# A change to a kernel

A Trainium2 kernel in Tile. Each change is traced through the code before it is run; then its result is given, and at the end why.

## The inputs

From the reference program:

~~~python
D_MODEL = 2048
BATCH = 1
SEQ = 256
DEPTH = 2
N_MIXERS = 2
GLA_HEADS = 4
GLA_DK = D_MODEL // 2
GLA_DV = D_MODEL
GLA_DK_HEAD = GLA_DK // GLA_HEADS
GLA_DV_HEAD = GLA_DV // GLA_HEADS
GLA_RANK = 16
GLA_TAU = 16.0
GLA_CHUNK = 64
FOX_HEADS = 16
FOX_HEAD_DIM = D_MODEL // FOX_HEADS
FOX_Q_BLOCK = 128
D_FF = 5632
CONV_WIDTH = 3
NORM_EPS = 1e-6
MOD_SCALE = 0.1
kernel_name = "hybrid_gla_fox_convffn_adaln"
_drawn_inputs = setup_inputs
def setup_inputs(seed: int = 0) -> dict:
    key = jax.random.key(seed)
    ks = jax.random.split(key, 24)
    n_gla = (DEPTH + 1) // 2
    n_fox = DEPTH // 2
    f32 = jnp.float32
    def w(k, shape, fan_in, scale=1.0):
        return (scale * fan_in ** -0.5) * jax.random.normal(k, shape, f32)
    def gain(k, shape):
        return 1.0 + 0.05 * jax.random.normal(k, shape, f32)
    gla_in = 2 * GLA_DK + 2 * GLA_DV + GLA_RANK
    fox_in = 4 * D_MODEL + FOX_HEADS
    return {
        "x": jax.random.normal(ks[0], (BATCH, SEQ, D_MODEL), f32),
        "c": jax.random.normal(ks[1], (BATCH, D_MODEL), f32),
        "w_mod": w(ks[2], (DEPTH, D_MODEL, 6 * D_MODEL), D_MODEL, MOD_SCALE),
        "b_mod": 0.02 * jax.random.normal(ks[3], (DEPTH, 6 * D_MODEL), f32),
        "norm_mix": gain(ks[4], (DEPTH, D_MODEL)),
        "norm_ffn": gain(ks[5], (DEPTH, D_MODEL)),
        "gla_w_in": w(ks[6], (n_gla, D_MODEL, gla_in), D_MODEL),
        "gla_w_gate": w(ks[7], (n_gla, GLA_RANK, GLA_DK), GLA_RANK),
        "gla_b_gate": 0.1 * jax.random.normal(ks[8], (n_gla, GLA_DK), f32),
        "gla_norm": gain(ks[9], (n_gla, GLA_DV)),
        "gla_w_out": w(ks[10], (n_gla, GLA_DV, D_MODEL), GLA_DV),
        "fox_w_in": w(ks[11], (n_fox, D_MODEL, fox_in), D_MODEL),
        "fox_b_f": 3.0 + 0.5 * jax.random.normal(ks[12], (n_fox, FOX_HEADS), f32),
        "fox_q_norm": gain(ks[13], (n_fox, FOX_HEAD_DIM)),
        "fox_k_norm": gain(ks[14], (n_fox, FOX_HEAD_DIM)),
        "fox_w_out": w(ks[15], (n_fox, D_MODEL, D_MODEL), D_MODEL),
        "ffn_w_up": w(ks[16], (DEPTH, D_MODEL, 2 * D_FF), D_MODEL),
        "ffn_conv_w": w(ks[17], (DEPTH, CONV_WIDTH, 2 * D_FF), CONV_WIDTH),
        "ffn_conv_b": 0.02 * jax.random.normal(ks[18], (DEPTH, 2 * D_FF), f32),
        "ffn_w_down": w(ks[19], (DEPTH, D_FF, D_MODEL), D_FF),
        "norm_final": gain(ks[20], (D_MODEL,)),
    }
def setup_inputs(seed=0):
    import zlib
    import numpy as np
    out = dict(_drawn_inputs(seed))
    spreads = {}
    factors = {'fox_q_norm': 8.0, 'fox_k_norm': 8.0, 'ffn_conv_b': 3.043}
    for name, (base, spread) in spreads.items():
        noise = np.random.default_rng([zlib.crc32(name.encode()), seed]).standard_normal(out[name].shape)
        drawn = base * np.exp(spread * noise) if base else spread * noise
        out[name] = __import__('jax').numpy.asarray(drawn.astype(out[name].dtype))
    for name, factor in factors.items():
        out[name] = (out[name] * factor).astype(out[name].dtype)
    return out
~~~

## The kernel

This version passes the check below. Parts that the changes do not touch are left out, as marked.

~~~python
from collections import deque
from contextlib import ExitStack
import concourse.bass as bass
import concourse.tile as tile
from concourse import mybir
from concourse.masks import make_identity
from concourse._compat import with_exitstack
F32 = mybir.dt.float32
F32R = mybir.dt.float32r
BF16 = mybir.dt.bfloat16
I32 = mybir.dt.int32
AF = mybir.ActivationFunctionType
ALU = mybir.AluOpType
AX = mybir.AxisListType
PSUM = bass.MemoryType.PSUM
P = 128
D = 2048
T = 256
TT = T // P
KT = D // P
DFF = 5632
FT = DFF // P
EPS = 1e-6
RANK = 16
CH = 64
GH = 4
FH = 16
SECT = {"sh_m": 0, "sc_m": 1, "g_m": 2, "sh_f": 3, "sc_f": 4, "g_f": 5}
# ... lines 29 to 38 left out
HEAD = 4
# ... lines 40 to 44 left out
TAIL = 3
# ... lines 46 to 50 left out
PS = (6, 2)
# ... lines 52 to 83 left out
):
    nc = tc.nc
    const = ctx.enter_context(tc.tile_pool(name="const", bufs=1))
    ring = ctx.enter_context(tc.tile_pool(name="ring", bufs=RING))
    big = ctx.enter_context(tc.tile_pool(name="big", bufs=NBIG))
    accp = ctx.enter_context(tc.tile_pool(name="accp", bufs=2))
    split = ctx.enter_context(tc.tile_pool(name="split", bufs=AHEAD + 1))
    tmp = ctx.enter_context(tc.tile_pool(name="tmp", bufs=2))
    dram = ctx.enter_context(tc.tile_pool(name="dram", bufs=1, space=bass.MemoryType.DRAM))
    psA = ctx.enter_context(tc.tile_pool(name="psA", bufs=PS[0], space=PSUM))
    psM = ctx.enter_context(tc.tile_pool(name="psM", bufs=PS[1], space=PSUM)) if PS[1] else psA
    cnt = [0]
    order = {"v": None, "c": None, "f": None, "w": None, "t": None}
    def nm(s):
        cnt[0] += 1
        return f"{s}_{cnt[0]}"
    def bigt(shape, s="big"):
        return big.tile(shape, F32, tag="s8", name=nm(s))
    def ringt(shape, s="w"):
        return ring.tile(shape, F32, tag="w", name=nm(s))
    def t2(s="t2"):
        return tmp.tile([P, 512], F32, tag="t2", bufs=T2, name=nm(s))
    def t23(s="t2"):
        return t2(s).rearrange("p (j t) -> p j t", j=2)
    def t1(s="t1"):
        return tmp.tile([P, T], F32, tag="t1", bufs=T1, name=nm(s))
    def split_pair(n_, moving):
        o1, o2 = (0, 0) if moving else HELD
        hi = split.tile([P, WCOLS], F32R, tag="wh", name=nm("wh"))[:, o1:o1 + n_]
        lo = split.tile([P, WCOLS], F32R, tag="wl", name=nm("wl"))[:, o2:o2 + n_]
        return hi, lo
    def split_w(src, moving, after=None):
        n_ = src.shape[-1]
# ... lines 117 to 127 left out
    def misc():
        return psM.tile([P, 512], F32, tag="m" if PS[1] else "a", name=nm("pm"))
    ident = const.tile([P, P], F32, name="ident")
# ... lines 131 to 136 left out
    onesD = const.tile([P, P], F32, name="onesD")
# ... lines 138 to 140 left out
    epsc = const.tile([P, 1], F32, name="epsc")
# ... lines 142 to 157 left out
    for key, src, cnt_r in (
        ("nmix", norm_mix.rearrange("l (r p) -> (l r) p", p=P), 2 * KT),
        ("nffn", norm_ffn.rearrange("l (r p) -> (l r) p", p=P), 2 * KT),
        ("nfin", norm_final.rearrange("(r p) -> r p", p=P), KT),
        ("gnorm", gla_norm.rearrange("l (r p) -> (l r) p", p=P), KT),
        ("qn", fox_q_norm, 1),
# ... lines 164 to 178 left out
    nc.scalar.activation(cth, craw, AF.Tanh, scale=0.5)
# ... lines 180 to 188 left out
    for hh in range(2):
        brows.append(ringt([P, P], "brow"))
        nc.scalar.dma_start(out=brows[hh][:96, :], in_=b_mod[hh].rearrange("(r p) -> r p", p=P))
    def turn_rows():
        pv = misc()
        nc.tensor.transpose(pv[:, :nrows], rows[:nrows, :], ident[:nrows, :nrows])
        nc.vector.tensor_copy(out=vec[:, :nrows], in_=pv[:, :nrows])
        nc.vector.tensor_scalar_mul(vec[:, r0["qn"]:r0["qn"] + 1], vec[:, r0["qn"]:r0["qn"] + 1], float(P) ** -0.5)
        pb = misc()
        for hh in range(2):
            nc.tensor.transpose(pb[:, hh * 96:(hh + 1) * 96], brows[hh][:96, :], ident[:96, :96])
        nc.vector.tensor_copy(out=bm, in_=pb[:, :192])
    R88 = 2 * FT
    cw = const.tile([P, 8, R88], F32, name="cw")
    def load_conv():
        cr = ringt([P, 8, P], "crow")
        nc.sync.dma_start(out=cr[:R88, 0:6, :], in_=ffn_conv_w.rearrange("l t (r p) -> r (l t) p", p=P))
        nc.sync.dma_start(out=cr[:R88, 6:8, :], in_=ffn_conv_b.rearrange("l (r p) -> r l p", p=P))
        def turn(j0):
            def f():
                pc = misc()
                with tc.issue_after(order["mm"]):
                    for j in range(4):
                        nc.tensor.transpose(pc[:, j * R88:(j + 1) * R88], cr[:R88, j0 + j, :], ident[:R88, :R88])
                nc.vector.tensor_copy(out=cw[:, j0:j0 + 4, :], in_=pc[:, :4 * R88].rearrange("p (j r) -> p j r", j=4))
            return f
        side.extend([lambda: None] * 9 + [turn(0), lambda: None, turn(4)])
    bfc = const.tile([FH, 1], F32, name="bfc")
    mod = const.tile([P, 12, KT], F32, name="mod")
# ... lines 218 to 224 stand in the diff
            if startup["left"] > 0 and startup["last"] is not None:
                startup["left"] -= 1
                es.enter_context(tc.issue_after(startup["last"]))
            startup["last"] = nc.sync.dma_start(out=out, in_=in_).ins
    def mod_tasks(l, key, f0=0, fn=D, wide=False, defer=False, turn=False):
        s = SECT[key]
        width = fn // -(-fn // 1024)
        per = 1
        while 2 * per * width <= (2048 if wide else 1024):
            per *= 2
        def chunk(c0, kt, st):
            def load():
                st[kt] = bigt([P, per, width], "wm") if wide else ringt([P, per, width], "wm")
                src = w_mod[l, kt * P:(kt + per) * P, s * D + c0:s * D + c0 + width]
                sync_load(st[kt], src.rearrange("(k p) m -> p k m", p=P))
            def f():
                wt = st.pop(kt)
                last = kt + per == KT
                for j in range(per):
                    k = kt + j
                    col = cT[:, k:k + 1]
                    if k == 0:
                        st["a"] = accp.tile([P, 1024], F32, tag="acc", name=nm("acc"))[:, :width]
                        nc.vector.tensor_scalar(out=st["a"], in0=wt[:, j, :], scalar1=col, scalar2=None, op0=ALU.mult)
                    else:
                        nc.vector.scalar_tensor_tensor(out=st["a"], in0=wt[:, j, :], scalar=col, in1=st["a"],
                                                       op0=ALU.mult, op1=ALU.add)
                if last and defer:
                    deferred.append(finish)
                elif last:
                    if not turn:
                        st["r"] = tmp.tile([P, 32], F32, tag="red32", name=nm("red"))
                        for q0 in range(0, width, 512):
                            qn = min(512, width - q0)
                            tq = t2("mt")[:, :qn]
# ... lines 260 to 263 left out
            def finish():
                m0, mn = c0 // P, width // P
                if defer:
                    pt = psA.tile([P, 512], F32, tag="a", name=nm("pt"))
# ... lines 268 to 273 left out
                else:
                    pt = misc()
                    nc.tensor.matmul(pt[:, :4 * mn], quad, st["r"][:, :4 * mn], start=True, stop=True)
                for q0 in range(0, mn if turn else 0, 4):
                    pt = misc()
# ... lines 279 to 286 left out
                dst = mod[:, l * 6 + s, m0:m0 + mn]
# ... lines 288 to 291 left out
            def into(dst, red, m0, mn, b0):
                if defer or turn:
                    nc.vector.tensor_tensor(out=dst, in0=red[:, :mn], in1=bm[:, b0:b0 + mn], op=ALU.add)
                else:
                    pt = red
# ... lines 297 to 308 left out
        for c0 in range(f0, f0 + fn, width):
# ... lines 310 to 318 left out
    side = deque()
# ... lines 320 to 360 left out
    def drain_side():
        while side:
            side.popleft()()
# ... lines 364 to 389 left out
    xT = const.tile([P, KT, T], F32, name="xT")
    def fetch_x():
        xs = [bigt([P, D], "xtok") for _ in range(TT)]
        for tt in range(TT):
            nc.sync.dma_start(out=xs[tt], in_=x[0, tt * P:(tt + 1) * P, :])
        return xs
    def load_x(xs, between):
        for m in range(0, KT, 2):
            px = misc()
            for j in range(2):
                for tt in range(TT):
                    order["x"] = nc.tensor.transpose(px[:, j * T + tt * P:j * T + (tt + 1) * P],
                                                     xs[tt][:, (m + j) * P:(m + j + 1) * P], ident).ins
            nc.scalar.copy(out=xT[:, m:m + 2, :], in_=px.rearrange("p (j t) -> p j t", j=2))
            stat(m)
        half_sum()
        with tc.issue_after(between()):
            token_sum(ss["t"][:, 0, :], True, True)
    ss = {}
    def stat(m, end=False):
        if m == 0:
            ss["t"] = tmp.tile([P, 2, T], F32, tag="ss", bufs=1, name=nm("ss"))
            nc.scalar.activation(ss["t"], xT[:, 0:2, :], AF.Square)
            return
        sq = t23("sq")
        order["a"] = nc.scalar.activation(sq, xT[:, m:m + 2, :], AF.Square).ins
        if end and m == KT // 2:
            warm = tmp.tile([P, 1], F32, tag="warm", bufs=1, name=nm("warm"))
            nc.scalar.activation(warm, sq[:, 0, 0:1], AF.Abs_reciprocal_sqrt, bias=epsc)
        nc.vector.tensor_tensor(out=ss["t"], in0=ss["t"], in1=sq, op=ALU.add)
    def last_stat(m):
        sq = t2("sq")[:, :T]
        order["a"] = nc.scalar.activation(sq, xT[:, m, :], AF.Square).ins
# ... lines 423 to 445 stand in the diff
        nc.vector.tensor_tensor(out=ss["t"][:, 0, :], in0=ss["t"][:, 0, :], in1=ss["t"][:, 1, :], op=ALU.add)
# ... lines 447 to 459 stand in the diff
        nc.gpsimd.tensor_scalar(out=v, in0=src, scalar1=scale, scalar2=EPS, op0=ALU.mult, op1=ALU.add)
        def rest():
            with tc.issue_after(order["c"]):
                nc.scalar.activation(q, v, AF.Abs_reciprocal_sqrt)
            nc.gpsimd.tensor_tensor(out=t, in0=v, in1=q, op=ALU.mult)
            nc.gpsimd.tensor_tensor(out=t, in0=t, in1=q, op=ALU.mult)
            nc.gpsimd.tensor_scalar(out=t, in0=t, scalar1=-0.5, scalar2=1.5, op0=ALU.mult, op1=ALU.add)
            nc.gpsimd.tensor_tensor(out=q, in0=t, in1=q, op=ALU.mult)
        return rest
    def token_rstd(q, n_):
        root_step(q, ss["p"][:, :n_], t1("ra")[:, :n_])
    def root_step(q, src, t):
        order["r"] = nc.scalar.activation(q, src, AF.Abs_reciprocal_sqrt, bias=epsc).ins
        refine(q, src, t)
    def refine(q, src, t):
        nc.vector.scalar_tensor_tensor(out=t, in0=src, scalar=EPS, in1=q, op0=ALU.add, op1=ALU.mult)
        nc.vector.scalar_tensor_tensor(out=t, in0=t, scalar=-0.5, in1=q, op0=ALU.mult, op1=ALU.mult)
        return nc.vector.scalar_tensor_tensor(out=q, in0=t, scalar=1.5, in1=q, op0=ALU.add, op1=ALU.mult).ins
    def lazy(make, nk, ahead, block=None):
        made = []
        def get(k, ahead=ahead):
            top = nk - 1 if block is None else min(b for b in (*block, nk) if b > k) - 1
            while len(made) <= min(k + ahead, top):
                made.append(make(len(made)))
            return made[k]
        return get
    def make_h(l, kind):
        rb = tmp.tile([P, T + 48], F32, tag="rb", bufs=1, name=nm("rb"))[:, :T]
# ... lines 488 to 492 left out
        def first_part(m, on_act):
            t = t1("hn")
            sc, sh = cols(m)
            ins = nc.vector.tensor_tensor(out=t, in0=xT[:, m, :], in1=rb, op=ALU.mult).ins
# ... lines 497 to 501 left out
        def begin():
# ... lines 503 to 510 left out
            with tc.issue_after(order["u"]):
                edge = first_part(0, False)
# ... lines 513 to 532 left out
        def make(m):
# ... lines 534 to 542 left out
            if lead and m < 2:
                nc.vector.tensor_scalar(out=t, in0=t, scalar1=sc, scalar2=sh, op0=ALU.mult, op1=ALU.add)
                ins = nc.vector.tensor_tensor(out=lo, in0=t, in1=hi.bitcast(F32), op=ALU.subtract).ins
                if m == 0:
                    w_, wh_, wl_ = st.pop("late")
                    with tc.issue_after(ins):
                        ins = nc.vector.tensor_tensor(out=wl_[:, 512:], in0=w_[:, 512:],
# ... lines 550 to 592 left out
    def raw_operand(tiles, nk):
        st = {}
        def make(k):
            if k % 4 == 0:
                st["t"] = big.tile([P, 2, 4, T], F32R, tag="s8", name=nm("op"))
            if k % 2 == 0:
                hi, lo = st["t"][:, 0, k % 4:k % 4 + 2, :], st["t"][:, 1, k % 4:k % 4 + 2, :]
                src = tiles[k // 8][:, k % 8:k % 8 + 2, :]
# ... lines 601 to 606 left out
    def plan_stream(w, kts, cols, moving=False):
        for kt in kts:
            plan.append((w, kt, 1, tuple(cols), moving))
# ... lines 610 to 612 left out
    def next_w(kt, cols, hold=None):
        i = fetched["use"]
        assert plan[i][1] == kt and plan[i][3] == tuple(cols), (plan[i][1:], kt, cols)
        fetched["use"] += 1
        run, look = AHEAD if hold is None else hold, LOOK
        if i < STAGE:
            run, look = min(run, STAGE - i), 1
        elif i < NEAR:
            look = 2
        split_to(min(i + 1 + run, len(plan)), look)
        return splits.popleft()
    def second_split():
# ... lines 625 to 627 left out
        src, mov = raws.popleft()
        hi, lo = split_pair(src.shape[-1], mov)
        splits.append((hi, lo))
        def half(i):
            cs = slice(512 * i, 512 * i + 512)
# ... lines 633 to 653 left out
    def split_to(end, look=LOOK):
        while fetched["split"] < end:
            load_to(fetched["split"] + look)
            with ExitStack() as es:
                after = None
                if gate:
                    first, after = gate.popleft()
# ... lines 661 to 663 left out
    def banks():
        return [psA.tile([P, 2, T], F32, tag="a", name=nm("pa")) for _ in range(4)]
# ... lines 666 to 669 left out
    def stream_a(kts, cols, rhs, done=None, base=None):
        ps = banks()
        held = []
        preload([p.rearrange("p j t -> p (j t)") for p in ps], base)
        def mms(m, k, wh, wl, rh, rl, n_=None):
            first, last = base is None and k == kts[0], k == kts[-1]
            ms = slice(m * P, (m + 1) * P)
            o = ps[m // 2][:, m % 2, :]
            for i, (w_, r_) in enumerate(((wh, rh), (wh, rl), (wl, rh))):
                if n_ is None or n_ == i:
                    with ExitStack() as es:
                        if order["t"] is not None:
                            es.enter_context(tc.issue_after(order["t"]))
                            order["t"] = None
                        mm = nc.tensor.matmul(o, w_[:, ms], r_, start=(first and i == 0 and m % 2 == 0),
                                              stop=last and i == 2, skip_group_check=True)
            order["mm"] = mm.ins
            return mm.ins
        def by_part(ms, *parts):
            edge = None
            for args, n_ in parts:
                with ExitStack() as es:
# ... lines 692 to 695 left out
                    edge = edge_
        for k in kts:
            rh, rl = rhs(k)
            tail = done is not None and k in kts[-TAIL:]
            wh, wl = next_w(k, cols, kts[-1] - k + 1 if tail else None)
# ... lines 701 to 703 left out
            if base is not None and k in kts[:2]:
# ... lines 705 to 710 left out
                elif k == kts[1]:
                    for args in held:
                        for m in range(4):
                            mms(m, *args)
                while k == kts[1] and held:
                    args = held.pop(0)
                    for m in range(4, 8):
                        mms(m, *args)
            elif fresh["h"]:
                args = (k, wh, wl, rh, rl)
                fresh["h"] -= 1
                if fresh["h"] == 3:
                    held.append(args)
                elif fresh["h"] == 2:
                    by_part(range(8), *lead_parts(held.pop(), args))
                else:
                    by_part(range(8), *((args, i) for i in (FIRST_ORDER if kts[0] == 0 and k else (0, 1, 2))))
            else:
                for m in range(8):
                    mms(m, k, wh, wl, rh, rl)
            tick()
        if done is not None:
            split_to(min(fetched["use"] + 1, len(plan)))
            if len(deferred) > 1:
                deferred.pop(0)()
            order["m"] = None
            for m in TURNS:
                with ExitStack() as es:
                    if order["m"] is not None:
                        es.enter_context(tc.issue_after(order["m"]))
                    for args in held:
                        edge = mms(m, *args)
                order["m"] = edge
                done(m, ps)
# ... lines 745 to 758 stand in the diff
                    if n_ is None or n_ == i:
                        mm = nc.tensor.matmul(o, l_[:, ts_], w_[:, hs_], start=first and i == 0, stop=last and i == 2,
                                              skip_group_check=True)
            order["mm"] = mm.ins
            return mm.ins
        def by_part(*parts):
            edge = None
            for args, n_ in parts:
                with ExitStack() as es:
                    if edge is not None:
                        es.enter_context(tc.issue_after(edge))
                    for tt in range(TT):
                        edge_ = mms(tt, *args, n_)
# ... lines 772 to 779 stand in the diff
                fresh["h"] -= 1
                if fresh["h"] == 2:
                    by_part(*lead_parts(*held))
                    held.clear()
                elif fresh["h"] < 2:
                    by_part(*((held[0], i) for i in FIRST_ORDER))
                    held.clear()
            elif base is None or k != kts[0]:
                for tt in range(TT):
                    for args in held:
# ... lines 790 to 795 stand in the diff
        lhs(kts[0])
        nh, nl = next_w(kts[0], [(c0, nn)])
        for k in kts:
            lh, ll = lhs(k)
            cs = slice((k - kts[0]) * nn, (k - kts[0]) * nn + P)
            first, last = k == kts[0], k == kts[-1]
            nc.tensor.matmul(pa[:, :T], nh[:, cs], lh, start=first, stop=False)
            nc.tensor.matmul(pa[:, :T], nh[:, cs], ll, start=False, stop=False)
            nc.tensor.matmul(pa[:, :T], nl[:, cs], lh, start=False, stop=last)
        return pa
    def residual(l, key, m0):
        def done(i, ps):
            pair, j, m = i // 2, i % 2, m0 + i
            nc.vector.scalar_tensor_tensor(out=xT[:, m, :], in0=ps[pair][:, j, :], scalar=modcol(l, key, m),
                                           in1=xT[:, m, :], op0=ALU.mult, op1=ALU.add)
            if m >= KT - 6:
                last_stat(m)
            elif j == 1:
                stat(m0 + 2 * pair, m0 > 0)
# ... lines 815 to 836 stand in the diff
        nc.scalar.activation(e, z, AF.Abs)
        nc.scalar.activation(e, e, AF.Exp, scale=-1.0)
        nc.scalar.activation(e, e, AF.Ln, bias=1.0)
        nc.vector.scalar_tensor_tensor(out=dst, in0=z, scalar=0.0, in1=e, op0=ALU.min, op1=ALU.subtract)
    def gla(l, h):
        parts = {}
        pieces = [("a", 6144), ("q", 0), ("k", 1024), ("v0", 2048), ("v1", 3072), ("r0", 4096), ("r1", 5120)]
        def piece(key, kts, c0):
            if key == "a":
                return narrow(kts, c0, RANK, h)
            base = parts.get(key)
            if key[0] == "v":
                return stream_b(kts, c0, h, base)
            return [p.rearrange("p j t -> p (j t)") for p in stream_a(kts, [(c0, 1024)], h, base=base)]
        def fold(key, ps):
            if key == "a":
                if key not in parts:
                    parts[key] = tmp.tile([RANK + 1, 3 * P], F32, tag="k1", bufs=1, name="aT")
                    nc.vector.memset(parts[key], 1.0)
                    with tc.issue_after(order["l"]):
                        nc.vector.tensor_copy(out=parts[key][:RANK, :T], in_=ps[:RANK, :T])
                else:
                    with tc.issue_after(order["l"]):
                        nc.vector.tensor_tensor(out=parts[key][:RANK, :T], in0=parts[key][:RANK, :T],
                                                in1=ps[:RANK, :T], op=ALU.add)
                return
            if key not in parts:
                parts[key] = bigt([P, 4, 512], key)
            with tc.issue_after(order["c"]):
                for b in range(4):
                    nc.scalar.copy(out=parts[key][:, b, :], in_=ps[b])
# ... lines 868 to 871 left out
        for n_ in range(len(BLOCKS) - 1):
            run(ORDERS[n_], ALL[STARTS[n_]:STARTS[n_ + 1]])
        kts = ALL[STARTS[-2]:]
        return kts, pieces, piece, fold, parts
    def gla_rest(l, kts, pieces, piece, fold, parts):
# ... lines 877 to 886 left out
            def f():
                pz = misc()
                nc.tensor.matmul(pz, aT[:, tt * P:(tt + 1) * P], wg[:, hf * 512:(hf + 1) * 512],
                                 start=True, stop=True)
                nc.scalar.copy(out=la[:, tt, hf * 512:(hf + 1) * 512], in_=pz)
            return f
        def gate_ls():
            last = None
            for fn, kw in ((AF.Abs, {}), (AF.Exp, {"scale": -1.0}), (AF.Ln, {"bias": 1.0})):
                with ExitStack() as es:
                    if last is not None:
                        es.enter_context(tc.issue_after(last))
                    for tt in range(TT):
                        src = la if fn == AF.Abs else le
                        last = nc.scalar.activation(le[:, tt, :], src[:, tt, :], fn, **kw).ins
# ... lines 902 to 908 left out
            def f():
                pb = misc()
                pb3 = pb.rearrange("p (j t) -> p j t", j=2)
                for j in range(2):
                    for tt in range(TT):
                        nc.tensor.matmul(pb3[:, j, tt * P:(tt + 1) * P], la[:, tt, (f0 + j) * P:(f0 + j + 1) * P],
                                         mgla, start=True, stop=True)
                nc.scalar.activation(eb[:, f0:f0 + 2, :], pb3, AF.Exp)
                nc.scalar.activation(enb[:, f0:f0 + 2, :], pb3, AF.Exp, scale=-1.0)
                bs = t23("bs")
                nc.scalar.copy(out=bs, in_=pb3)
                for j in range(2):
                    b3 = bs[:, j, :192].rearrange("p (n c) -> p n c", c=CH)
                    e3 = ee[:, f0 + j, :].rearrange("p (n c) -> p n c", c=CH)
                    nc.vector.tensor_tensor(out=e3, in0=b3[:, :, CH - 1:CH].to_broadcast([P, 3, CH]), in1=b3,
                                            op=ALU.subtract)
                nc.scalar.activation(ee[:, f0:f0 + 2, :], ee[:, f0:f0 + 2, :], AF.Exp)
            return f
        for tt in range(TT):
# ... lines 928 to 935 left out
        drain_side()
# ... lines 937 to 941 left out
            def f():
                fs = slice(f0, f0 + 4)
                nc.vector.scalar_tensor_tensor(out=qd[:, fs, :], in0=qd[:, fs, :], scalar=1.0 / 16.0,
                                               in1=eb[:, fs, :], op0=ALU.mult, op1=ALU.mult)
                dec1 = eb[:, fs, 127:128].to_broadcast([P, 4, CH])
                dec2 = eb[:, fs, 191:192].to_broadcast([P, 4, CH])
                nc.vector.tensor_tensor(out=q23[:, fs, 0:64], in0=qd[:, fs, 128:192], in1=dec1, op=ALU.mult)
                nc.vector.tensor_tensor(out=q23[:, fs, 64:128], in0=qd[:, fs, 192:256], in1=dec2, op=ALU.mult)
                nc.vector.tensor_tensor(out=q23[:, fs, 128:192], in0=q23[:, fs, 64:128], in1=dec1, op=ALU.mult)
# ... lines 951 to 956 left out
            def f():
                fs = slice(f0, f0 + 4)
                nc.vector.tensor_tensor(out=kend[:, fs, :], in0=kinv[:, fs, :192], in1=ee[:, fs, :], op=ALU.mult)
                nc.vector.tensor_tensor(out=kinv[:, fs, :], in0=kinv[:, fs, :], in1=enb[:, fs, :], op=ALU.mult)
# ... lines 961 to 972 left out
        def scores(hd):
            def f():
                pace["acc"] += 0.4
                pa_ = misc()
                for m_ in range(4):
                    for n_ in range(m_, 4):
                        col = n_ * CH if m_ < 2 else 256 + (n_ - 2) * CH
                        row = (m_ % 2) * CH
                        src = kinv if n_ == m_ else kend
                        qs = qside(n_, m_)
                        for j in range(2):
                            fi = 2 * hd + j
                            nc.tensor.matmul(pa_[row:row + CH, col:col + CH], src[:, fi, m_ * CH:(m_ + 1) * CH],
                                             qs(fi), start=(j == 0), stop=(j == 1))
                at = t2("at")
                nc.gpsimd.memset(at[CH:P, 0:CH], 0.0)
                nc.gpsimd.memset(at[CH:P, 256:256 + CH], 0.0)
                nc.scalar.copy(out=at[0:CH, 0:384], in_=pa_[0:CH, 0:384])
                nc.vector.tensor_copy(out=at[CH:P, CH:256], in_=pa_[CH:P, CH:256])
                nc.vector.tensor_copy(out=at[CH:P, 320:384], in_=pa_[CH:P, 320:384])
                dv = at.rearrange("p (j t) -> p j t", j=2)[:, :, 0:P]
                nc.gpsimd.affine_select(out=dv, in_=dv, pattern=[[0, 2], [1, P]], compare_op=ALU.is_ge,
                                        fill=0.0, base=0, channel_multiplier=-1)
                ats[hd] = at
            return f
        def apply(hd):
            def f():
# ... lines 1000 to 1002 left out
                for b in range(2):
                    po = misc().rearrange("p (j t) -> p j t", j=2)
# ... lines 1005 to 1010 left out
                    sq = t23("gsq")
                    sqs.append(sq)
                    nc.scalar.activation(sq, po, AF.Square)
                    m0 = hd * 4 + b * 2
# ... lines 1015 to 1023 left out
            def f():
                sq = ats.pop(hd)
                pq = misc()
                with tc.issue_after(order["mm"]):
                    for tt in range(TT):
                        nc.tensor.matmul(pq[:, tt:tt + 1], sq[:, 0, tt * P:(tt + 1) * P], one, start=True, stop=True)
                nc.vector.tensor_copy(out=pvar[:, 2 * hd:2 * hd + 2], in_=pq[:, 0:2])
# ... lines 1031 to 1033 left out
            def f():
                roots[hd] = table_root(grs[:, 2 * hd:2 * hd + 4], pvar[:, 2 * hd:2 * hd + 4], 1.0 / 512.0)
# ... lines 1036 to 1039 left out
            def f():
                pb = bcast_cols([grs[:, 2 * hd:2 * hd + 1], grs[:, 2 * hd + 1:2 * hd + 2]])
                m = hd * 4
                o = oT[m // 8][:, m % 8:m % 8 + 4, :]
                nc.vector.tensor_tensor(out=o, in0=o, in1=pb[:, :T].rearrange("p (o t) -> p o t", o=1)
                                        .to_broadcast([P, 4, T]), op=ALU.mult)
# ... lines 1046 to 1050 left out
        drain_side()
# ... lines 1052 to 1055 left out
            def f():
                r_ = parts["r%d" % g][:, b, :]
                th = t2("th")
                nc.scalar.activation(th, r_, AF.Silu)
                o = oT[g][:, 2 * b:2 * b + 2, :].rearrange("p j t -> p (j t)")
                nc.vector.tensor_tensor(out=o, in0=o, in1=th, op=ALU.mult)
# ... lines 1062 to 1066 left out
        side.extend(open_gate(0, b) for b in range(4))
# ... lines 1068 to 1070 left out
        drain_side()
        side.extend(open_gate(1, b) for b in range(4))
# ... lines 1073 to 1083 left out
    def fox(l, h):
# ... lines 1085 to 1114 left out
                    st = big.tile([P, 2, 512], F32R, tag="s8", name=nm("nw"))
# ... lines 1116 to 1142 left out
        def qk_group(c0, gain, dst):
            ps = stream_b(ALL, c0, h)
            tok = bigt([P, 4, 512], "tok")
            var = tmp.tile([P, 16], F32, tag="qvar", name=nm("qvar"))
            rs = tmp.tile([P, 16], F32, tag="qrs", name=nm("qrs"))
# ... lines 1148 to 1152 left out
            for b in range(4):
                sq = t2("sqq")
                nc.scalar.activation(sq, tok[:, b, :], AF.Square)
                nc.vector.tensor_reduce(out=var[:, b * 4:(b + 1) * 4], in_=sq.rearrange("p (h d) -> p h d", h=4),
                                        axis=AX.X, op=ALU.add)
            rsqrt(rs, var, 1.0 / P, 16)
            tok4 = tok.rearrange("p b (h d) -> p (b h) d", h=4)
            def fin(hp):
                def f():
                    pt = misc().rearrange("p (j t) -> p j t", j=2)
                    for j in range(2):
                        hh = hp * 2 + j
                        for tt in range(TT):
                            blk = (tt * 2 + hh // 4) * 4 + hh % 4
                            nc.vector.tensor_scalar(out=tok4[:, blk, :], in0=tok4[:, blk, :],
                                                    scalar1=rs[:, blk:blk + 1], scalar2=None, op0=ALU.mult)
                            nc.tensor.transpose(pt[:, j, tt * P:(tt + 1) * P], tok4[:, blk, :], ident)
                    nc.scalar.activation(dst[:, hp * 2:hp * 2 + 2, :], pt, AF.Identity, scale=gain)
# ... lines 1171 to 1210 left out
            def f():
                s = pts.pop(hd)
                p_ = misc()
                for b in range(3):
                    nc.tensor.transpose(p_[:, b * P:(b + 1) * P], s[:, b * P:(b + 1) * P], ident)
                pts[hd] = t2("pt")[:, :3 * P]
                nc.scalar.copy(out=pts[hd], in_=p_[:, :3 * P])
            return f
        def apply(hd):
            def f():
                pt = pts.pop(hd)
                po = misc()
                nc.tensor.matmul(po[:, 0:T], vt[0][:, hd * P:(hd + 1) * P], pt[:, 0:T], start=True, stop=False)
                nc.tensor.matmul(po[:, P:T], vt[1][:, hd * P:(hd + 1) * P], pt[:, T:3 * P], start=False, stop=True)
                nc.scalar.activation(oT[hd // 8][:, hd % 8, :], po[:, :T], AF.Copy, scale=0.5)
# ... lines 1226 to 1243 left out
            def f():
                o = oT[g][:, 2 * b:2 * b + 2, :]
                nc.vector.scalar_tensor_tensor(out=o, in0=th, scalar=1.0, in1=o, op0=ALU.add, op1=ALU.mult)
            return f
        rhs = raw_operand(oT, KT)
        for g in range(2):
            ps = stream_a(ALL, [(3 * D + g * 1024, 1024)], h)
            if g == 1:
                drain_side()
# ... lines 1253 to 1264 left out
    def ffn(l, h, first_blocks):
# ... lines 1266 to 1275 left out
            def f():
                y = conv(u, m)
                nc.scalar.activation(u, y, AF.Silu)
            return f
        def val(u, m, sg):
            def f():
                y = conv(u, FT + m)
                nc.vector.tensor_tensor(out=act[m // 8][:, m % 8, :], in0=sg, in1=y, op=ALU.mult)
            return f
        def drain_psum(ps, u=None):
            u = bigt([P, 8, T], "u") if u is None else u
            for b in range(4):
                nc.scalar.copy(out=u[:, 2 * b:2 * b + 2, :], in_=ps[b])
# ... lines 1289 to 1295 left out
        if n_first:
            kts, between, after = first_blocks
# ... lines 1298 to 1300 left out
            for c0 in groups[:n_first]:
                us[c0] = drain_psum(stream_a(kts, [(c0, 1024)], h))
            rest = ALL[len(kts):]
        for gi, c0 in enumerate(groups):
            if gi < n_first:
                drain_psum(stream_a(rest, [(c0, 1024)], h, base=us[c0].rearrange("p (b j) t -> p b (j t)", j=2)),
                           us[c0])
            else:
                if n_first and gi == n_first:
                    after()
                us[c0] = drain_psum(stream_a(ALL, [(c0, 1024)], h))
            g = gi // 2
            if gi % 2 == 0:
                side.extend(gate(us[c0][:, m, :], g * 8 + m) for m in range(8))
            else:
                side.extend(val(us[c0][:, m, :], g * 8 + m, us[groups[gi - 1]][:, m, :]) for m in range(8))
        rhs = raw_operand(act, FT)
        side.appendleft(lambda: rhs(0))
# ... lines 1319 to 1342 stand in the diff
        for g in range(5):
            groups += [g * 1024, DFF + g * 1024]
        n_first = FIRST[l]
        for c0 in groups[:n_first]:
            plan_stream(w, ALL[:8], [(c0, 1024)])
        for gi, c0 in enumerate(groups):
# ... lines 1349 to 1355 stand in the diff
                queue(mod_tasks(l, key + kind, f0, 1024, defer=f0 > 0 and key == "sh_"))
    gla_cols = {"q": 0, "k": 1024, "v0": 2048, "v1": 3072, "r0": 4096, "r1": 5120}
    def plan_piece(key, kts):
        if key == "a":
            plan.append((gla_w_in[0], kts[0], len(kts), ((6144, RANK),), False))
        else:
            plan_stream(gla_w_in[0], kts, [(gla_cols[key], 1024)], key[0] == "v")
    for n_, k0 in enumerate(STARTS[:-1]):
        for key in ORDERS[n_]:
            plan_piece(key, ALL[k0:STARTS[n_ + 1]])
    for g in range(2):
        plan_stream(gla_w_out[0], ALL, [(g * 1024, 1024)])
    plan_ffn(0)
    for c0 in (2 * D, 2 * D + 1024, 0, D, 1024, D + 1024, 3 * D, 3 * D + 1024):
        plan_stream(fox_w_in[0], ALL, [(c0, 1024)], c0 < 3 * D)
    for g in range(2):
        plan_stream(fox_w_out[0], ALL, [(g * 1024, 1024)])
    plan_ffn(1)
    early = {}
    def early_load(key, f0, j):
        early[key, f0, j] = wt = bigt([P, 4, HEAD * P], "wm")
        c0 = SECT[key] * D + f0 * P
        src = w_mod[0, 4 * j * P:(4 * j + 4) * P, c0:c0 + HEAD * P]
        sync_load(wt, src.rearrange("(k p) m -> p k m", p=P))
    def early_sum(key, f0, j):
        wt = early.pop((key, f0, j))
        if j == 0:
            early[key, f0] = psA.tile([P, 512], F32, tag="a", name=nm("pe"))
        for g in range(4):
            mm = nc.tensor.matmul(early[key, f0][32 * g:32 * g + 32, :], cz[:, 4 * j + g, :], wt[:, g, :],
                                  start=(j == 0), stop=(j == 3), skip_group_check=True)
        return mm.ins
    def early_finish(key, f0):
        rows_ = t2("er")
        order["f"] = nc.scalar.copy(out=rows_, in_=early.pop((key, f0))).ins
        pt = misc()
# ... lines 1392 to 1394 left out
        dst = mod[:, SECT[key], f0:f0 + HEAD]
# ... lines 1396 to 1403 left out
    for args in todo[:WIDE]:
# ... lines 1405 to 1414 left out
    for i, args in enumerate(todo):
# ... lines 1416 to 1451 left out
    args = gla(0, h)
# ... lines 1453 to 1456 left out
    gla_rest(0, *args)
# ... lines 1458 to 1464 left out
    def between():
        drain_bg()
        queue(mod_tasks(0, "g_f"))
        queue_halves(1, "m")
        pace["bg"] = SLOW
    def settle():
        set_pace(N2)
        load_gate()
    ffn(0, lazy(make_h(0, "f"), KT, 2, (8,)), (ALL[:8], between, settle))
    drain_bg()
    queue(mod_tasks(1, "g_m"))
    queue_halves(1, "f")
    set_pace(N3)
    pace["acc"] = -2.0
    fox(1, lazy(make_h(1, "m"), KT, 2))
    drain_bg()
    queue(mod_tasks(1, "g_f"))
    set_pace(N4)
# ... lines 1483 to 1507 stand in the diff
_OUTS = [((1, T, D), "float32")]
def kernel(**inputs):
    import numpy as _np
    import concourse.bacc as _bacc
    import concourse.tile as _tile
    from concourse import mybir as _mybir
    from concourse.bass_utils import run_bass_kernel_spmd as _run
    nc = _bacc.Bacc("TRN2", target_bir_lowering=False, num_devices=1, dynamic_dma_scratch_size=1024)
    arrays, args = {}, []
    for name in _INS:
        a = _np.ascontiguousarray(inputs[name])
        arrays[f"in_{name}_dram"] = a
        args.append(nc.dram_tensor(f"in_{name}_dram", a.shape, _mybir.dt.from_np(a.dtype), kind="ExternalInput").ap())
    for i, (shape, dtype) in enumerate(_OUTS):
        dt = _mybir.dt.from_np(_np.dtype(dtype))
        args.append(nc.dram_tensor(f"out_{i}_dram", shape, dt, kind="ExternalOutput").ap())
    with _tile.TileContext(nc, schedule_with_timeline_sim=True) as tc:
        kernel_body(tc, *args)
    r = _run(nc, [arrays], core_ids=[0])
    return r.results[0]["out_0_dram"]
~~~

## The check

Each version is built for the chip and then run in the instruction-level simulator with its race detector on. The run must end, and the outputs must be finite and agree with the reference within bounds. A version can fail by a data race, a semaphore race, a deadlock, NaN or inf, wrong values, a read of memory that it has not written, or a refusal by the build. The simulator fills memory that was never written with NaN and refuses most reads of bytes that still belong to an earlier tile. Tile gives a tile its slot at its first write; tiles of one tag take their slots in the order in which the code first writes them, while other ready work may be reordered; a deadlock over slots is found when the kernel is built.

## Change 1, to the kernel above

~~~diff
--- before.py
+++ after.py
@@ -218,7 +218,6 @@
     bg = deque()
     deferred = []
     resting = deque()
-    fin = {}
     startup = {"last": None, "left": SLOAD}
     def sync_load(out, in_):
         with ExitStack() as es:
@@ -423,23 +422,12 @@
         if m in (KT - 6, KT - 3):
             ss["q"] = sq
         elif m == KT - 1:
-            if fin:
-                ss["last"] = sq
-                return
             with tc.issue_after(order["m"]):
                 token_sum(ss["t"][:, 0, :], True, False)
                 token_sum(ss["q"], False, False)
                 token_sum(sq, False, True)
         else:
             more(sq)
-    def fills():
-        last = [psA.tile([P, 512], F32, tag="a", name=nm("po")) for _ in range(TT)]
-        fin["last"] = last
-        with tc.issue_after(order["e"]):
-            for m in (KT - 4, KT - 2, KT - 3):
-                for tt in range(TT):
-                    nc.tensor.transpose(last[tt][:, (m % 4) * P:(m % 4 + 1) * P], xT[:, m, tt * P:(tt + 1) * P], ident)
-            transpose_out(KT - 6, 2, order["g"])
     def more(sq):
         order["g"] = nc.vector.tensor_tensor(out=ss["t"][:, 0, :], in0=ss["t"][:, 0, :], in1=sq, op=ALU.add).ins
     def half_sum():
@@ -447,13 +435,7 @@
     def token_sum(sq, first, last):
         if first:
             ss["p"] = misc()
-        if not fin:
-            order["s"] = nc.tensor.matmul(ss["p"][:, :T], onesD, sq, start=first, stop=last, skip_group_check=True).ins
-            return
-        for tt in range(TT):
-            order["s"] = nc.tensor.matmul(ss["p"][:, tt:tt + 1], sq[:, tt * P:(tt + 1) * P], onesD[:, 0:1],
-                                          start=(first and tt == 0), stop=(last and tt == 1),
-                                          skip_group_check=True).ins
+        order["s"] = nc.tensor.matmul(ss["p"][:, :T], onesD, sq, start=first, stop=last, skip_group_check=True).ins
     def table_root(q, src, scale):
         v = tmp.tile([P, 16], F32, tag="rs_v", name=nm("rv"))[:, :4]
         t = tmp.tile([P, 16], F32, tag="rs_t", name=nm("rt"))[:, :4]
@@ -745,14 +727,14 @@
         return ps
     def lead_parts(a, b):
         return (a, 0), (a, 2), (b, 0), (a, 1), (b, 2), (b, 1)
-    def stream_b(kts, c0, lhs, base=None, extra=None):
+    def stream_b(kts, c0, lhs, base=None, extra=None, done=None):
         ps = [b.rearrange("p j t -> p (j t)") for b in banks()]
         preload(ps, base)
         held = []
-        def mms(tt, k, wh, wl, lh, ll, n_=None):
+        def mms(tt, k, wh, wl, lh, ll, n_=None, half=None):
             first, last = base is None and k == kts[0], k == kts[-1]
             ts_ = slice(tt * P, (tt + 1) * P)
-            for hf in range(2):
+            for hf in range(2) if half is None else (half,):
                 hs_ = slice(hf * 512, (hf + 1) * 512)
                 o = ps[tt * 2 + hf]
                 for i, (l_, w_) in enumerate(((lh, wh), (ll, wh), (lh, wl))):
@@ -772,8 +754,11 @@
                     edge = edge_
         for k in kts:
             lh, ll = lhs(k)
-            wh, wl = next_w(k, [(c0, 1024)])
+            tail = done is not None and k in kts[-TAIL:]
+            wh, wl = next_w(k, [(c0, 1024)], kts[-1] - k + 1 if tail else None)
             held.append((k, wh, wl, lh, ll))
+            if tail:
+                continue
             if extra is not None:
                 extra(k)
             if base is None and fresh["h"]:
@@ -790,6 +775,17 @@
                         mms(tt, *args)
                 held.clear()
             tick()
+        if done is not None:
+            order["m"] = None
+            for tt in range(TT):
+                for hf in range(2):
+                    with ExitStack() as es:
+                        if order["m"] is not None:
+                            es.enter_context(tc.issue_after(order["m"]))
+                        for args in held:
+                            edge = mms(tt, *args, half=hf)
+                    order["m"] = edge
+                    done(tt, hf, ps)
         return ps
     def narrow(kts, c0, nn, lhs):
         pa = misc()
@@ -815,22 +811,11 @@
                 if m == KT - 7:
                     half_sum()
                     more(ss["q"])
-            if fin and m0 and pair == 1 and j == 1:
-                transpose_out(m0, 2)
-            if fin and m == KT - 1:
-                order["e"] = order["m"]
-                fills()
-                with tc.issue_after(order["e"]):
-                    token_sum(ss["t"][:, 0, :], True, False)
-                    token_sum(ss["q"], False, False)
-                    token_sum(ss["last"], False, True)
         return done
     def add_residual(l, key, kts, rhs):
         ps = stream_a(kts, [(0, 1024)], rhs)
         for m in range(8):
             residual(l, key, 0)(m, ps)
-        if l == 1 and key == "g_f":
-            prepare_out()
         stream_a(kts, [(1024, 1024)], rhs, residual(l, key, 8))
     ALL = list(range(KT))
     def log_sigmoid(dst, z, e, bias=None):
@@ -1319,24 +1304,71 @@
         u = drain_psum(stream_a(ALL, [(5 * 1024, 512), (DFF + 5 * 1024, 512)], h))
         side.extend(gate(u[:, m, :], 40 + m) for m in range(4))
         side.extend(val(u[:, 4 + m, :], 40 + m, u[:, m, :]) for m in range(4))
-        add_residual(l, "g_f", list(range(FT)), rhs)
-    def prepare_out():
-        nfb = bigt([P, D], "nfb")
-        nc.sync.dma_start(out=nfb, in_=norm_final.rearrange("(o d) -> o d", o=1).to_broadcast([P, D]))
-        fin["g"] = nfb
-        fin["o"] = [bigt([P, D], "ot") for _ in range(TT)]
-        for m in range(0, 8, 4):
-            side.append(lambda m=m: transpose_out(m, 4))
-    def transpose_out(m, n_, after=None):
-        for tt in range(TT):
+        if l == 1:
+            last_product(l, list(range(FT)), rhs)
+        else:
+            add_residual(l, "g_f", list(range(FT)), rhs)
+    def last_product(l, kts, rhs):
+        scr = dram.tile([KT, P], F32, name="scr")
+        gain_row = norm_final.rearrange("(o d) -> o d", o=1)
+        o, rows_ = [], []
+        ssq = tmp.tile([P, 2, 8], F32, tag="ssq", bufs=1, name="ssq")
+        def gate_row():
+            rows_.extend((bigt([P, D], "grow"), bigt([P, D], "nfb")))
             pt = misc()
-            for j in range(n_):
-                order["e"] = nc.tensor.transpose(pt[:, j * P:(j + 1) * P], xT[:, m + j, tt * P:(tt + 1) * P], ident).ins
-            cs = slice(m * P, (m + n_) * P)
-            with ExitStack() as es:
-                if after is not None:
-                    es.enter_context(tc.issue_after(after))
-                nc.vector.tensor_tensor(out=fin["o"][tt][:, cs], in0=pt[:, :n_ * P], in1=fin["g"][:, cs], op=ALU.mult)
+            nc.tensor.transpose(pt[:KT, :P], mod[:, l * 6 + SECT["g_f"], :], ident)
+            row = t1("gr")[:KT, :P]
+            nc.vector.tensor_copy(out=row, in_=pt[:KT, :P])
+            nc.sync.dma_start(out=scr, in_=row)
+            nc.sync.dma_start(out=rows_[0], in_=scr.rearrange("(o m) p -> o (m p)", o=1).to_broadcast([P, D]))
+            nc.sync.dma_start(out=rows_[1], in_=gain_row.to_broadcast([P, D]))
+        def by_tokens(tt, m0):
+            def f():
+                if m0 == 0:
+                    o.append(bigt([P, D], "ot"))
+                pt = misc()
+                for j in range(4):
+                    nc.tensor.transpose(pt[:, j * P:(j + 1) * P], xT[:, m0 + j, tt * P:(tt + 1) * P], ident)
+                nc.scalar.copy(out=o[tt][:, m0 * P:(m0 + 4) * P], in_=pt)
+            return f
+        def add(tt, q, src):
+            cs = slice(q * 512, (q + 1) * 512)
+            dst = o[tt][:, cs]
+            y = t2("yg")
+            nc.vector.tensor_tensor(out=y, in0=src, in1=rows_[0][:, cs], op=ALU.mult)
+            nc.vector.tensor_tensor(out=dst, in0=dst, in1=y, op=ALU.add)
+            nc.scalar.activation(y, dst, AF.Square, scale=float(D) ** -0.5, accum_out=ssq[:, tt, q:q + 1])
+            if q < 2:
+                nc.vector.tensor_tensor(out=dst, in0=dst, in1=rows_[1][:, cs], op=ALU.mult)
+        ps = stream_b(kts, 0, rhs)
+        drain_side()
+        first = bigt([P, 4, 512], "fh")
+        for b in range(4):
+            nc.scalar.copy(out=first[:, b, :], in_=ps[b])
+        side.extend([lambda: None] * 4)
+        side.extend(by_tokens(tt, m0) for tt in range(TT) for m0 in range(0, KT, 4))
+        side.append(gate_row)
+        side.extend([lambda: None] * 4)
+        side.extend(lambda tt=tt, hf=hf: add(tt, hf, first[:, tt * 2 + hf, :]) for tt in range(TT) for hf in range(2))
+        side.append(lambda: nc.scalar.activation(ssq[:, 0, 7:8], epsc, AF.Abs_reciprocal_sqrt))
+        def done(tt, hf, ps):
+            add(tt, 2 + hf, ps[tt * 2 + hf])
+            if hf == 0:
+                return
+            v, q, t = (ssq[:, tt, j:j + 1] for j in (4, 5, 6))
+            nc.vector.tensor_reduce(out=v, in_=ssq[:, tt, 0:4], axis=AX.X, op=ALU.add)
+            nc.scalar.activation(q, v, AF.Abs_reciprocal_sqrt, bias=epsc)
+            refine(q, v, t)
+            for i in (0, 2, 1, 3):
+                cs = slice(i * 512, (i + 1) * 512)
+                dst = o[tt][:, cs]
+                if i < 2:
+                    nc.scalar.activation(dst, dst, AF.Identity, scale=q)
+                else:
+                    nc.vector.scalar_tensor_tensor(out=dst, in0=dst, scalar=q, in1=rows_[1][:, cs], op0=ALU.mult,
+                                                   op1=ALU.mult)
+                nc.sync.dma_start(out=out[0, tt * P:(tt + 1) * P, cs], in_=dst)
+        stream_b(kts, 1024, rhs, done=done)
     def plan_ffn(l):
         w = ffn_w_up[l]
         groups = []
@@ -1349,7 +1381,7 @@
             plan_stream(w, ALL[8:] if gi < n_first else ALL, [(c0, 1024)])
         plan_stream(w, ALL, [(5 * 1024, 512), (DFF + 5 * 1024, 512)])
         for g in range(2):
-            plan_stream(ffn_w_down[l], range(FT), [(g * 1024, 1024)])
+            plan_stream(ffn_w_down[l], range(FT), [(g * 1024, 1024)], l == 1)
     def queue_halves(l, kind):
         for f0 in (0, 1024):
             for key in ("sc_", "sh_"):
@@ -1483,25 +1515,6 @@
     pace["acc"] = -2.0
     ffn(1, lazy(make_h(1, "f"), KT, 2), None)
     assert fetched["use"] == len(plan) and not side and not bg and not pending
-    rs = tmp.tile([P, 2], F32, tag="tq", name=nm("tq"))
-    token_rstd(rs, 2)
-    last = fin["last"]
-    for m in (KT - 1,):
-        for tt in range(TT):
-            with tc.issue_after(order["s"]):
-                nc.tensor.transpose(last[tt][:, (m % 4) * P:(m % 4 + 1) * P], xT[:, m, tt * P:(tt + 1) * P], ident)
-    for m in range(0, KT, 4):
-        cs = slice(m * P, (m + 4) * P)
-        for tt in range(TT):
-            dst = fin["o"][tt][:, cs]
-            if m == KT - 4:
-                nc.vector.scalar_tensor_tensor(out=dst, in0=last[tt], scalar=rs[:, tt:tt + 1], in1=fin["g"][:, cs],
-                                               op0=ALU.mult, op1=ALU.mult)
-            elif tt == 0:
-                nc.vector.tensor_scalar(out=dst, in0=dst, scalar1=rs[:, 0:1], scalar2=None, op0=ALU.mult)
-            else:
-                nc.scalar.activation(dst, dst, AF.Identity, scale=rs[:, 1:2])
-            (nc.sync if tt == 0 else nc.scalar).dma_start(out=out[0, tt * P:(tt + 1) * P, cs], in_=dst)
 _INS = ["x", "c", "w_mod", "b_mod", "norm_mix", "norm_ffn", "gla_w_in", "gla_w_gate", "gla_b_gate", "gla_norm",
         "gla_w_out", "fox_w_in", "fox_b_f", "fox_q_norm", "fox_k_norm", "fox_w_out", "ffn_w_up", "ffn_conv_w",
         "ffn_conv_b", "ffn_w_down", "norm_final"]
~~~

### Trace

1. Hunks in diff order.
   - 218: `fin = {}` goes.
   - 423 and 447: the `fin` branches of `last_stat` and `token_sum` go, and so does `fills` (two psA banks).
   - 745 to 790: `stream_b` gains `done`, a three-step tail in `held`, and `half` in `mms`.
   - 815: the `fin` branches of `residual` and `add_residual` go.
   - 1319: `prepare_out` and `transpose_out` go. `last_product` comes, with DRAM tile `scr` [16,128], `ssq` [P,2,8], five s8 tiles (`fh`, two `ot`, `grow`, `nfb`), t1 `gr` and t2 `yg`.
   - 1349: the layer 1 down weights are planned with `moving` true.
   - 1483: the final scaling block goes.

2. Are there leftover names? `fin` survives in the printed code only as the local `def fin(hp)` in `qk_group`. `fills`, `prepare_out` and `transpose_out` have no printed caller left. `last_stat`, `more` and `half_sum` still serve the other residuals, and their non-`fin` path is the text that stays. Lines left out cannot be checked for `fin`.

3. Does the plan match its consumer? `next_w` asserts `plan[i][3] == tuple(cols)`. The plan has `(0,1024)` for 44 values of k, then `(1024,1024)` for 44. The calls are `stream_b(kts, 0, rhs)` and `stream_b(kts, 1024, rhs, done=done)`, so they agree. `moving` only picks column offsets 0,0 in `split_pair`, as for the fox streams that already use `stream_b`.

4. Matmul operands: `l_[:, ts_]` is [128,128] of the activation operand, and `w_[:, hs_]` is [128,512]. The output `ps[tt*2+hf]` is [128,512] fp32, which is one 2 KiB bank. The output partitions are tokens and the columns are features `q*512` onward.

5. PSUM flags in the second stream. For k=0, `first` is true and i=0 gives `start=True` once per bank, because each half is its own bank. At k=20 there is no start. For k=41, 42 and 43, `tail` is true: the arguments go into `held` and `continue` skips the matmuls. Then for (tt,hf) = (0,0), (0,1), (1,0), (1,1), nine matmuls each accumulate into bank tt*2+hf, and `stop` falls on k=43, i=2. Every bank gets 44*3 products, with none twice: `held` is cleared at k=40 by the ordinary branch, provided `fresh["h"]` is 0. It counts down over the first steps of a new `h`, which the up-projection consumed.

6. Can the held weight pairs starve the split pool? The hold is `kts[-1]-k+1`, so 3, 2, 1 for k=41, 42, 43, and the end is clamped by `len(plan)`. Three live pairs is what the `stream_a` tail holds with the same arithmetic in the same pool.

7. PSUM slots: the first stream takes four psA banks, and four `nc.scalar.copy(out=first[:, b, :], in_=ps[b])` read them. The second stream takes four of six, so at most two wait on those copies. The copies need only earlier matmuls and the slot of `first`.

8. Side queue: 4 fillers, 8 `by_tokens`, `gate_row`, 4 fillers, 4 adds and 1 table warm-up make 22 entries. The second stream ticks for k=0 to 40, that is 41 times. The body of `tick` is not printed; the filler lists elsewhere suit one entry per tick. On that reading `by_tokens` falls on ticks 5 to 12, `gate_row` on 13, the adds on 18 to 21 and the warm-up on 22. `rows_` and `o` are then filled before `done(0,0)`.

9. Does `gate_row` read `mod[:, 11, :]` before it is written? The g_f tasks are queued before `ffn(1)`: width 1024, `per` 1, so 32 tasks. `ffn(1)` has 176 ticks in the up-projection, then 44, then about 13 before the read. The old kernel read columns 0 to 7 before the second stream, but columns 8 to 15 only in its `done`. The pace N4 is unseen, so the upper half rests on about 233 ticks being enough for 32 tasks. That is likely, but no printed line closes it.

10. Slots of s8. Suppose `rhs` keeps all 11 operand tiles (44/4). The old code then had 11 plus `nfb` and two `ot` at the start of the second stream, which is 14. Now `first` makes 12. `ot` 0 comes at tick 5, when operand tile 0 has had its last reads: 10+2=12. `ot` 1 comes at about tick 9: 9+3=12. The two rows come at tick 13, with three tiles done: 8+5=13. Each wait is on matmuls that come earlier in program order, so no cycle appears. If `rhs` rebuilds its tiles instead, six `act` tiles, a few operands and five new ones come to a similar number.

11. DRAM round trip: `mod[:, 11, :]` [128,16] is transposed to `pt[:16,:128]`, copied to `row`, written to `scr`, and read back as `(o m) p -> o (m p)`, [1,2048] broadcast to 128 partitions. Element m*128+p is the gate of feature m*128+p, as `modcol` has it. Is the read ordered after the write? The Trainium skill's DMA page says one queue does not order them, only the completion semaphore does. `scr` is a pool tile, so that dependency is tracked and a wait is placed. The row order also matches the xT transposes.

12. Arithmetic: `o` holds x by tokens; `add` forms x + y*gate. `Square` with scale D^-0.5 sums squares over 512 columns divided by 2048 into `ssq[:, tt, q]`. Four columns sum to the mean square. For q<2 the gain is multiplied in after the square, and `done` applies only `q`. For q≥2 `done` applies both. `refine` is one Newton step with EPS. Do the `ssq` columns have writers? 0 and 1 come from the side adds, 2 and 3 from `done`, 4 from the reduce, 5 from the root, 6 from `refine` before its read. Column 7 is never read. `accum_out` has one write per column. The ScalarE activation tables page says the accumulator output adds along the free dimension; whether the destination is itself overwritten is not stated, and overwriting is the plain meaning.

13. Engine rules: `add` on VectorE has at most one PSUM input (`src`, when `done` calls it), and the other input is in SBUF. GpSimd touches nothing new. The fp32 transposes write four disjoint 128-column blocks of one bank and never accumulate, so the bank's repeated clears are harmless. VectorE reads bank 0 while TensorE writes bank 1, a different bank.

14. Cycles through `issue_after(order["m"])`: each edge points to an earlier matmul of the same engine. `yg` tiles are short-lived and their readers follow at once. Each output slice is written to HBM once, 2 tiles by 4 slices.

15. Weighing: no printed line yields a fault. The riskiest new access is the read of all 16 gate columns at tick 13, followed by the `scr` round trip. Tile tracking closes the latter; the former rests on the many earlier ticks. Slot demand peaks at about 13 against 14 before. The forecast is a pass.

Verdict before the run: it passes the check (chance of passing: 80 in 100).

### Result

The version passed the check.

## Why change 1 passed

A near version deadlocked:

~~~text
DeadlockException: Deadlock detected!
Tile ot_3567_25537 (needed by I-25906, InstTensorCopy from kernel.py::1330) is waiting for a slot of tag 's8' of pool 'big' (bufs=12); all of that tag's slots are held by act_2832_19513, act_2833_19514, act_2834_19515, act_2835_19516, grow_3565_25535, nfb_3564_25532, op_3508_25041, op_3579_25584, op_3595_25676, op_3610_25763, op_3627_25856, ot_3566_25536.
Tile pm_3654_26016 (needed by I-26017, InstMatmult from kernel.py::1329) is waiting for a slot of tag 'm' of pool 'psM' (bufs=2); all of that tag's slots are held by pm_3635_25901, pm_3647_25972.
[cut]
~~~

From that version to this one (the hunks that bear on the fault; one other is left out):

~~~diff
--- before.py
+++ after.py
@@ -1310,11 +1310,10 @@
             add_residual(l, "g_f", list(range(FT)), rhs)
     def last_product(l, kts, rhs):
-        gain = bigt([P, D], "nfb")
-        nc.sync.dma_start(out=gain, in_=norm_final.rearrange("(o d) -> o d", o=1).to_broadcast([P, D]))
         scr = dram.tile([KT, P], F32, name="scr")
-        grow = bigt([P, D], "grow")
-        o = [bigt([P, D], "ot") for _ in range(TT)]
+        gain_row = norm_final.rearrange("(o d) -> o d", o=1)
+        o, rows_ = [], []
         ssq = tmp.tile([P, 2, 8], F32, tag="ssq", bufs=1, name="ssq")
         def gate_row():
+            rows_.extend((bigt([P, D], "grow"), bigt([P, D], "nfb")))
             pt = misc()
             nc.tensor.transpose(pt[:KT, :P], mod[:, l * 6 + SECT["g_f"], :], ident)
@@ -1322,7 +1321,10 @@
             nc.vector.tensor_copy(out=row, in_=pt[:KT, :P])
             nc.sync.dma_start(out=scr, in_=row)
-            nc.sync.dma_start(out=grow, in_=scr.rearrange("(o m) p -> o (m p)", o=1).to_broadcast([P, D]))
+            nc.sync.dma_start(out=rows_[0], in_=scr.rearrange("(o m) p -> o (m p)", o=1).to_broadcast([P, D]))
+            nc.sync.dma_start(out=rows_[1], in_=gain_row.to_broadcast([P, D]))
         def by_tokens(tt, m0):
             def f():
+                if m0 == 0:
+                    o.append(bigt([P, D], "ot"))
                 pt = misc()
                 for j in range(4):
@@ -1330,25 +1332,26 @@
                 nc.scalar.copy(out=o[tt][:, m0 * P:(m0 + 4) * P], in_=pt)
             return f
-        side.append(gate_row)
-        side.extend(by_tokens(tt, m0) for m0 in range(0, KT, 4) for tt in range(TT))
         def add(tt, q, src):
             cs = slice(q * 512, (q + 1) * 512)
+            dst = o[tt][:, cs]
             y = t2("yg")
-            nc.vector.tensor_tensor(out=y, in0=src, in1=grow[:, cs], op=ALU.mult)
-            def f():
-                dst = o[tt][:, cs]
-                nc.vector.tensor_tensor(out=dst, in0=dst, in1=y, op=ALU.add)
-                nc.scalar.activation(y, dst, AF.Square, scale=float(D) ** -0.5, accum_out=ssq[:, tt, q:q + 1])
-                if q < 2:
-                    nc.vector.tensor_tensor(out=dst, in0=dst, in1=gain[:, cs], op=ALU.mult)
-            return f
+            nc.vector.tensor_tensor(out=y, in0=src, in1=rows_[0][:, cs], op=ALU.mult)
+            nc.vector.tensor_tensor(out=dst, in0=dst, in1=y, op=ALU.add)
+            nc.scalar.activation(y, dst, AF.Square, scale=float(D) ** -0.5, accum_out=ssq[:, tt, q:q + 1])
+            if q < 2:
+                nc.vector.tensor_tensor(out=dst, in0=dst, in1=rows_[1][:, cs], op=ALU.mult)
         ps = stream_b(kts, 0, rhs)
         drain_side()
-        for tt in range(TT):
-            for hf in range(2):
-                side.append(add(tt, hf, ps[tt * 2 + hf]))
+        first = bigt([P, 4, 512], "fh")
+        for b in range(4):
+            nc.scalar.copy(out=first[:, b, :], in_=ps[b])
+        side.extend([lambda: None] * 4)
+        side.extend(by_tokens(tt, m0) for tt in range(TT) for m0 in range(0, KT, 4))
+        side.append(gate_row)
+        side.extend([lambda: None] * 4)
+        side.extend(lambda tt=tt, hf=hf: add(tt, hf, first[:, tt * 2 + hf, :]) for tt in range(TT) for hf in range(2))
         side.append(lambda: nc.scalar.activation(ssq[:, 0, 7:8], epsc, AF.Abs_reciprocal_sqrt))
         def done(tt, hf, ps):
-            add(tt, 2 + hf, ps[tt * 2 + hf])()
+            add(tt, 2 + hf, ps[tt * 2 + hf])
             if hf == 0:
                 return
~~~

The `s8` slots of `big` are the tightest place: the message gives `bufs=12`. One operand tile serves four k, so 44 give 11, all kept until the second stream reads them for the last time.

The near version ran the transposes during the first stream. Its message counts 4 `act`, 5 `op`, `grow`, `nfb` and one `ot`: 12 held, with `ot_3567` waiting. The copy into it could not run, and the `psM` pair then blocked a transpose on TensorE. Even later, 11 operands plus `grow`, `nfb` and two `ot` would be 15.

Here the first stream adds no such tile. After it, 11 operands plus `first` make 12. The four fillers put `o.append(bigt([P, D], "ot"))` after k=3, the last read of operand tile 0 (at one side entry per tick; `tick` is not printed). The second `ot` comes after k=7. At one side entry per tick, 8 operands, `first`, two `ot` and `grow` would make 12 at `gate_row`, after k=12; `nfb` would get its slot after k=15, and the four further fillers would put the first `add` after k=17.

The deciding rule, from the message and the check: a tile takes its slot at its first write, and a tag has only `bufs` slots.

On a chip. No chip run of this version is shown, and a pass in the simulator leaves that open.

The trace in hindsight. The forecast was right. Step 10 decided it, and its order of release holds for the two `ot` tiles. False in step 10: "which is 14" and "8+5=13" as tiles held at once, since the pool has 12 slots. Also, at one side entry per tick, "Each wait is on matmuls that come earlier in program order": `nfb` would come after k=12 but wait for operand tile 3, last read at k=15, and be safe because its first reader would come after k=17. False in step 15: "peaks at about 13 against 14 before"; at most 12 are held. Steps 5, 8 and 9 rested on unprinted lines (`fresh`, `tick`, the pace). The result settles the doubts on slots, gate columns and accumulator output in the simulator.

To carry over. When long-lived tiles join a tag whose operand tiles are kept for a second pass, count the tag's live tiles at each new first write against `bufs`, and check that the matmul which frees the needed slot does not itself depend on that write.
